# A change to a kernel

A Trainium2 kernel in Tile. Each change is traced through the code before it is run; then its result is given, and at the end why.

## The inputs

From the reference program:

~~~python
D_MODEL = 1024
BATCH = 1
SEQ = 256
DEPTH = 2
N_MIXERS = 2
N_A_LAYERS = (DEPTH + 1) // 2
N_B_LAYERS = DEPTH // 2
N_VRES = max(N_B_LAYERS - 1, 0)
D_FF = 2816
CHUNK = 128
D_SGU = 2 * D_MODEL
SGU_GROUPS = 16
SGU_GROUP_DIM = D_SGU // SGU_GROUPS
RWKV_HEAD = 64
RWKV_HEADS = D_MODEL // RWKV_HEAD
DECAY_LORA = 64
AAA_LORA = 64
MV_LORA = 32
GATE_LORA = 160
GN_EPS = 64e-5
LN_EPS = 1e-5
DN_ALPHA = (2 * DEPTH) ** 0.25
DN_BETA = (8 * DEPTH) ** -0.25
kernel_name = "hybrid_sgu_rwkv7_macaron_deepnorm"
_first_inputs = setup_inputs
_narrow_inputs = setup_inputs
~~~

The reference program's inputs, by name, type and shape:

~~~text
x: float32 [1, 256, 1024]
ln_g: float32 [2, 3, 1024]
ln_b: float32 [2, 3, 1024]
ffn_w_in: float32 [2, 2, 1024, 5632]
ffn_w_out: float32 [2, 2, 2816, 1024]
sgu_w_in: float32 [1, 1024, 4096]
sgu_b_in: float32 [1, 4096]
sgu_ln_g: float32 [1, 2048]
sgu_ln_b: float32 [1, 2048]
sgu_w_sp: float32 [1, 16, 128, 128]
sgu_b_sp: float32 [1, 16, 128]
sgu_w_out: float32 [1, 2048, 1024]
rwkv_mu: float32 [1, 6, 1024]
rwkv_w_rkv: float32 [1, 3, 1024, 1024]
rwkv_w0: float32 [1, 1024]
rwkv_w1: float32 [1, 1024, 64]
rwkv_w2: float32 [1, 64, 1024]
rwkv_a0: float32 [1, 1024]
rwkv_a1: float32 [1, 1024, 64]
rwkv_a2: float32 [1, 64, 1024]
rwkv_v0: float32 [0, 1024]
rwkv_v1: float32 [0, 1024, 32]
rwkv_v2: float32 [0, 32, 1024]
rwkv_g1: float32 [1, 1024, 160]
rwkv_g2: float32 [1, 160, 1024]
rwkv_k_k: float32 [1, 1024]
rwkv_k_a: float32 [1, 1024]
rwkv_r_k: float32 [1, 16, 64]
rwkv_gn_g: float32 [1, 1024]
rwkv_gn_b: float32 [1, 1024]
rwkv_w_o: float32 [1, 1024, 1024]
~~~

## The kernel

This version passes the check below. Parts that the changes do not touch are left out, as marked.

~~~python
import contextlib
import math
import numpy as np
import concourse.bacc as bacc
import concourse.bass as bass
import concourse.tile as tile
from concourse import mybir
from concourse.bass_utils import run_bass_kernel_spmd
F32 = mybir.dt.float32
F32R = mybir.dt.float32r
AF = mybir.ActivationFunctionType
ALU = mybir.AluOpType
AX = mybir.AxisListType
PSUM = bass.MemoryType.PSUM
DRAM = bass.MemoryType.DRAM
PE = mybir.EngineType.PE
SP = mybir.EngineType.SP
ENG = {PE, SP}
P = 128
D = 1024
# ... lines 21 to 36 left out
def consts():
    i = np.arange(P)
    same = (i[:, None] // 64) == (i[None, :] // 64)
    tri = (same & (i[:, None] <= i[None, :])).astype(np.float32)
    s, t = (i % 64)[:, None], np.arange(64)[None, :]
    mask = np.concatenate([(s < t), (s <= t)], 1).astype(np.float32)
# ... lines 43 to 48 left out
class Stream:
# ... lines 50 to 54 left out
        self.behind = ()
        self.ring = [None] * (N_W + N_WX)
    def add(self, parts):
# ... lines 58 to 111 left out
        self.behind = pair
    def get(self, i):
        return self.done[i]
class Builder:
# ... lines 116 to 137 left out
    def flush(self):
# ... lines 139 to 141 left out
    def after(self, inst, other):
        self.tc.add_manual_dep(inst.ins, other.ins.name, NOSYNC, reason="slot")
# ... lines 144 to 159 left out
        ps = self.tpb()
        for n in ns:
            self.nc.tensor.matmul(ps[:, :n], lhsT=self.ones[:, 0:P], rhs=self.ones[:, :n], start=True, stop=True)
    def s4(self, name, dt=F32, x=False):
        self.n += 1
        if x:
            return self.xpool.tile([P, 1024], dt, tag="s4x", name=f"{name}_{self.n}", bufs=2 * N_WX)
        return self.sp.tile([P, 1024], dt, tag="s4", name=f"{name}_{self.n}")
    def small(self, name, shape, dt=F32, bufs=2):
        return self.sm.tile(shape, dt, tag=name, name=name, bufs=1 if name in ONCE or name[-1] in "01" else bufs)
    def bank(self, pool, tag, name):
        return pool.tile([P, 512], F32, tag=tag, name=name)
    def mmb(self):
        return self.bank(self.mmp, "mm", "mm")
    def tpb(self):
        return self.bank(self.tp, "tp", "tp")
    def accb(self):
        return self.bank(self.accp, "acc", "acc")
    def mm3(self, out, lh, ll, rh, rl, start, stop):
        mm = self.nc.tensor.matmul
        i = mm(out, lhsT=lh, rhs=rh, start=start, stop=False)
        mm(out, lhsT=lh, rhs=rl, start=False, stop=False)
        mm(out, lhsT=ll, rhs=rh, start=False, stop=stop)
# ... lines 183 to 185 left out
        return i, self.nc.vector.tensor_tensor(l, src, h.bitcast(F32), op=ALU.subtract)
    def transpose8(self, src, evac, qs=(0, 1)):
# ... lines 188 to 221 left out
    def layer_norm(self, acc, x, c, gb, store=None):
        nc = self.nc
        y = self.s4("y")
        st = self.small("st", [P, 2, 6])
# ... lines 226 to 264 left out
        st = {}
        def go(m, us):
            def f():
                if m not in st:
                    st[m] = self.mmb()
                self.proj(st[m], m, xs()[m], key, us)
                if us[-1] == 3:
                    done(m, st[m])
# ... lines 273 to 278 left out
        st = {}
        def go(u, m):
            def f():
                if m not in st:
                    st[m] = self.mmb()
                self.proj(st[m], m, xs()[m], key, [u])
                if u == 3:
                    done(m, st[m])
# ... lines 287 to 293 left out
        st = {}
        def go(us):
            def f():
                if not st:
                    st[0] = self.mmb()
                self.proj(st[0], m, xs()[m], key, us)
                if us[-1] == 3:
                    done(m, st[0])
# ... lines 302 to 306 left out
    def ffn(self, i, j, S, hooks=(), store=None):
# ... lines 308 to 315 left out
        st = {"xs": [None, None], "h": {}, "hT": {}, "n": [0, 0]}
        def cm(m):
            def f():
                st["xs"][m] = self.to_cm(S["x"][m])
# ... lines 320 to 323 left out
            def f(m, ps):
                if c not in st["h"]:
                    st["h"][c] = self.s4("h")
                hb = st["h"][c]
                o = m * 512
                nc.scalar.activation(hb[:, o + 256:o + 512], ps[:, 0:256], AF.Silu)
                nc.vector.tensor_tensor(hb[:, o:o + 256], hb[:, o + 256:o + 512], ps[:, 256:512], op=ALU.mult)
# ... lines 331 to 356 left out
            def f():
                S["x"][m] = self.layer_norm(st["acc"][m], S["x"][m], 0.5 / ALPHA, st["gb"], store and store[m])
            return f
        def gb():
# ... lines 361 to 402 left out
    def sgu(self, S):
# ... lines 404 to 412 left out
        st = {"xs": [None, None], "p": {}, "pT": {}, "u": {}, "n": [0, 0], "bc": {}}
        def cm(m):
            def f():
                st["xs"][m] = self.to_cm(S["x"][m])
# ... lines 417 to 439 left out
            def f(m, ps):
                h, s = p // 2, slice((p % 2) * 512, (p % 2) * 512 + 512)
                v = st["v"][m][h][:, s]
                nc.vector.tensor_tensor(v, ps, st["bv"][h][:, s], op=ALU.add)
                nc.scalar.activation(v, v, AF.Gelu)
                nc.vector.bn_stats(st["vst"][m][:, p, :], v)
            return f
        def vln(m, h):
            def f():
                if h == 0:
                    st["vmom", m] = self.moments(st["vst"][m], LN_EPS)
                mv, rs = st["vmom", m]
                v = st["v"][m][h]
                self.affine(v, mv, rs, st["g"][h], st["b"][h], v)
            return f
        def wspT(h):
            def f():
                def evac(q, ps):
                    nc.scalar.copy(st["wT"][h][:, q * 512:q * 512 + 512], ps)
                self.transpose8(st["wsp"][h], evac)
# ... lines 460 to 466 left out
            def f(m, ps):
                if (p, 0) not in st["u"]:
                    t = self.s4("u")
                    for mm in range(2):
                        st["u"][p, mm] = t[:, mm * 512:mm * 512 + 512]
                u = st["u"][p, m]
                h, s = p // 2, slice((p % 2) * 512, (p % 2) * 512 + 512)
                nc.vector.tensor_tensor(u, ps, st["bu"][h][:, s], op=ALU.add)
                nc.scalar.activation(u, u, AF.Gelu)
            return f
        def M(p):
# ... lines 478 to 493 left out
            def f():
                for m in range(2):
                    ps = self.tpb()
                    for i in range(4):
                        nc.tensor.transpose(ps[:, i * P:i * P + P], st["u"][p, m][:, i * P:i * P + P], self.ident)
                    t = self.s4("pT", F32R)
                    self.split(t[:, 0:512], t[:, 512:1024], ps)
                    st["pT"][p, m] = t
            return f
        def O(p, i, m):
            def f():
                t = st["pT"][p, m]
                n0 = st["n"][m]
                wh, wl = self.w(("so", 4 * p + i))
                for n in range(2):
                    s = slice(n * 512, n * 512 + 512)
                    self.mm3(st["acc"][m][n], t[:, i * P:i * P + P], t[:, 512 + i * P:512 + i * P + P],
                             wh[:, s], wl[:, s], n0 == 0, n0 == 15)
                st["n"][m] += 1
            self.op(f, ("so", 4 * p + i))
        def ln(m):
            def f():
                S["x"][m] = self.layer_norm(st["acc"][m], S["x"][m], 1.0 / ALPHA, st["gb"])
            return f
        def gb():
# ... lines 519 to 565 left out
    def rwkv(self, S):
        nc = self.nc
        a = {k[5:]: v for k, v in self.a.items() if k.startswith("rwkv_")}
        V, G, A = nc.vector, nc.gpsimd, nc.scalar
        mm = nc.tensor.matmul
        rw = lambda n, h, m: ("rw", n, h, m if {(n, 0), (n, 1)} & NATIVE else 0)
        for n in range(3):
            for h in range(2):
                for m in range(2):
                    self.def_cols(rw(n, h, m), a["w_rkv"][0, n], [h * 512])
                    if (n, m) in NATIVE:
                        self.native.add(rw(n, h, m))
        for k in range(8):
            self.def_rows(("rwo", k), a["w_o"][0, k * P:(k + 1) * P, :])
        st = {"xs": {}, "E": {}, "kk": [None, None], "kp": [None, None], "a": [None, None],
              "R": [None, None], "KB": [None] * 4, "KBT": {}, "A": {}, "VU": [None] * 4, "vb": [None, None],
              "sg": [None, None], "Y": {}, "o": {}, "xf": [None, None], "xx": [None, None]}
        def loads():
            for n in ("tri", "mask"):
                nc.sync.dma_start(getattr(self, n), self.a["c_" + n])
            mu = st["mu"] = self.small("mu", [48, P])
            nc.sync.dma_start(mu, a["mu"][0].rearrange("n (k p) -> (n k) p", p=P))
# ... lines 588 to 591 left out
            for n, b0 in (("w2", "w0"), ("a2", "a0")):
                t = self.s4(n)
                nc.sync.dma_start(t[:64, :], a[n][0])
                nc.sync.dma_start(t[64:65, :], a[b0])
                st[n] = t
        def start():
            mu, w = st["mu"], st["w1a1"]
            w4 = w.rearrange("p (k i e) -> p k i e", k=8, i=2)
            ps = self.tpb()
            nc.tensor.transpose(ps[:, :48], mu, self.ident[:48, :48])
            muT = self.small("muT", [P, 48])
# ... lines 603 to 605 left out
            for k in range(8):
                for i in range(2):
                    c = (3 + i) * 8 + k
                    A.activation(wm4[:, k, i, :], w4[:, k, i, :], AF.Copy, scale=muT[:, c:c + 1])
            st["mu"], st["w1a1"] = muT, (w, wm)
        def lora_g():
            st["g1"] = []
            for q in range(2):
                t = self.s4("g1")
                nc.sync.dma_start(t[:, :640].rearrange("p (k e) -> p k e", k=4),
                                  a["g1"][0, q * 512:q * 512 + 512, :].rearrange("(k p) e -> p k e", p=P))
                st["g1"].append(t)
        def lora_g2():
            t = self.s4("g2")
            nc.sync.dma_start(t, a["g2"][0, 0:P, :])
            t2 = self.s4("g2b")
            nc.sync.dma_start(t2[:32, :], a["g2"][0, P:160, :])
            st["g2"] = (t, t2)
        def params(*names):
            def f():
                for n in names:
                    src = a[n][0].rearrange("h j -> (h j)") if n == "r_k" else a[n][0]
                    st[n] = self.bcast(src, n)
            return f
        half = lambda q: slice(q * 512, q * 512 + 512)
        def cm(m, q):
            def f():
                if q == 0:
                    st["xf"][m], st["xx"][m] = self.s4("xf"), self.s4("xx")
                xf, xx = st["xf"][m], st["xx"][m]
                self.transpose8(S["x"][m], lambda q, ps: A.copy(xf[:, half(q)], ps), (q,))
                x3 = xf.rearrange("p (k t) -> p k t", k=8)
                d3 = xx.rearrange("p (k t) -> p k t", k=8)
                k = slice(q * 4, q * 4 + 4)
                V.tensor_tensor(d3[:, k, 1:P], x3[:, k, 0:P - 1], x3[:, k, 1:P], op=ALU.subtract)
                if m == 0:
                    V.tensor_scalar(d3[:, k, 0:1], x3[:, k, 0:1], -1.0, None, op0=ALU.mult)
                else:
                    p3 = st["xf"][0].rearrange("p (k t) -> p k t", k=8)
                    V.tensor_tensor(d3[:, k, 0:1], p3[:, k, P - 1:P], x3[:, k, 0:1], op=ALU.subtract)
            return f
# ... lines 647 to 654 stand in the diff
                    t = st["mix", n, m] = self.s4("mix", x=True)
                    if n > 2 or (n, m) in NATIVE:
                        st["xs"][n, m] = t
                    else:
                        st["xs"][n, m] = self.s4("mh", F32R, x=True), self.s4("ml", F32R, x=True)
                t, xs = st["mix", n, m], st["xs"][n, m]
                mix(n, m, q, t)
                if isinstance(xs, tuple):
                    self.split(xs[0][:, half(q)], xs[1][:, half(q)], t[:, half(q)])
            return f
        def lora1(m):
            def f():
                ps = self.tpb()
                for i, x in enumerate((st["xf"][m], st["xx"][m])):
                    for k in range(8):
                        s = slice(k * P, k * P + P)
                        mm(ps[:, :P], lhsT=st["w1a1"][i][:, s], rhs=x[:, s], start=i + k == 0, stop=i + k == 8)
                th, ah = self.small(f"th{m}", [65, P]), self.small(f"ah{m}", [65, P])
                V.memset(th[64:65, :], 1.0)
                V.memset(ah[64:65, :], 1.0)
                A.activation(th[:64, :], ps[:64, :P], AF.Tanh)
                A.copy(ah[:64, :], ps[64:128, :P])
                st["th", m], st["ah", m] = th, ah
            return f
        def lora2(m, n, name, th):
            def f():
                if n == 0:
                    st[name, m] = self.s4(name)
                ps = self.accb()
                mm(ps, lhsT=st[th, m], rhs=st[name][:65, half(n)], start=True, stop=True)
                A.activation(st[name, m][:, half(n)], ps, AF.Sigmoid)
            return f
        def decay(m, n):
            def f():
                if n == 0:
                    st["E"][m] = [self.s4(e) for e in ("Ep", "Em", "Ex")]
                Ep, Em, Ex = st["E"][m]
                s = half(n)
                ps = self.accb()
                mm(ps, lhsT=self.tri, rhs=st["w2", m][:, s], start=True, stop=True)
                A.activation(Ep[:, s], ps, AF.Exp, scale=-KAPPA)
                A.activation(Em[:, s], ps, AF.Exp, scale=KAPPA)
            return f
        def decay_x(m):
            def f():
                Ep, Em, Ex = st["E"][m]
                for c in range(2):
                    r = c * 64
                    DX.dma_start(Ex[r + 1:r + 64, :], Ep[r:r + 63, :])
                    DX.dma_start(Ex[r:r + 1, :], a_one)
            return f
        def decay_w(m):
            def f():
                if m == 0:
                    st["wc"] = self.small("wc", [P, 4, 8])
                for c in range(2 - m):
                    ch = 2 * m + c
                    DW.dma_start(self.dW[ch:ch + 1, :], st["E"][m][0][c * 64 + 63:c * 64 + 64, :])
                    DW.dma_start(st["wc"][:, ch, :], self.dW[ch].rearrange("(k p) -> p k", p=P))
            return f
        def kdone(h):
            def f(m, ps):
                if h == 0:
                    st["kk"][m], st["kp"][m] = self.s4("kk"), self.s4("kp")
                s = slice(h * 512, h * 512 + 512)
                V.tensor_tensor(st["kk"][m][:, s], ps, st["k_k"][:, s], op=ALU.mult)
                A.copy(st["kp"][m][:, s], ps)
            return f
        heads = lambda t: t.rearrange("p (h j) -> p h j", j=64)
        per_head = lambda t, n=NH: t.unsqueeze(2).broadcast_to([P, n, 64])
        def kprep(m, h):
            def f():
                s = half(h)
                kk, kp, at = st["kk"][m][:, s], st["kp"][m][:, s], st["a2", m][:, s]
# ... lines 729 to 731 left out
                A.activation(sq, kk, AF.Square)
                ss = self.small("ss", [P, 8])
                V.tensor_reduce(ss, heads(sq), axis=AX.X, op=ALU.add)
                V.tensor_scalar(ss, ss, 1e-24, None, op0=ALU.max)
                rn = self.rsqrt(ss, 8)
                V.scalar_tensor_tensor(sq, at, -1.0, st["k_a"][:, s], op0=ALU.add, op1=ALU.mult)
                V.scalar_tensor_tensor(kp, sq, 1.0, kp, op0=ALU.add, op1=ALU.mult)
                V.tensor_tensor(heads(kk), heads(kk), per_head(rn, 8), op=ALU.mult)
                V.tensor_tensor(at, at, kk, op=ALU.mult)
            return f
        lo, hi = slice(0, 64), slice(64, 128)
        def zb(m, h):
            def f():
                s = half(h)
                Ep, Em, Ex = st["E"][m]
                st["Z", m], st["B", m] = st["kk"][m], st["a2", m]
                kk, bt = st["Z", m][:, s], st["B", m][:, s]
                V.scalar_tensor_tensor(kk, kk, -1.0, Ex[:, s], op0=ALU.mult, op1=ALU.mult)
                V.tensor_tensor(bt, bt, Em[:, s], op=ALU.mult)
            return f
        def kn(m, h):
            def f():
                st["K", m] = st["E"][m][1]
                k = st["K", m][:, half(h)]
                V.tensor_tensor(k, st["kp"][m][:, half(h)], k, op=ALU.mult)
            return f
        def kb(m):
            def f():
                kn, bn = st["K", m], st["B", m]
                k0 = self.s4("KB")
                st["KB"][2 * m] = k0
                G.dma_start(k0[lo, :], kn[lo, :])
                G.dma_start(k0[hi, :], bn[lo, :])
                if m == 0:
                    k1 = self.s4("KB")
                    st["KB"][1] = k1
                    G.dma_start(k1[hi, :], kn[hi, :])
                    G.dma_start(k1[lo, :], bn[hi, :])
            return f
        def rdone(h):
# ... lines 772 to 782 stand in the diff
        def vdone(h):
            def f(m, ps):
                if h == 0:
                    st["vb"][m] = self.s4("vb")
                A.copy(st["vb"][m][:, h * 512:h * 512 + 512], ps)
            return f
        def vu(m, c):
            def f():
                t = st["VU"][2 * m + c] = self.s4("VU")
                r = slice(c * 64, c * 64 + 64)
                A.copy(t[r, :], st["vb"][m][r, :])
            return f
        def bonus(m, n):
            def f():
                if n == 0:
                    st["v", m], st["vb"][m] = st["vb"][m], self.s4("vb")
                v, vb = st["v", m][:, half(n)], st["vb"][m][:, half(n)]
                V.tensor_tensor(heads(vb), heads(v), per_head(st["R"][m][1][:, n * 8:n * 8 + 8], 8), op=ALU.mult)
                V.tensor_tensor(vb, vb, st["gn_b"][:, half(n)], op=ALU.add)
            return f
        def stash(m):
            def f():
                G.dma_start(self.dX[m], S["x"][m])
            return f
        def unstash(m):
            def f():
                S["x"][m] = self.s4("x")
                nc.sync.dma_start(S["x"][m], self.dX[m])
            return f
        def cm_zr(m, z, q):
            def f():
                if z == 0 and q == 0:
                    st["ZR", m] = [self.s4("ZR", x=True) for q in range(2)]
                src = st["R"][m][0] if z else st["Z", m]
                def evac(q, ps):
                    A.copy(st["ZR", m][q].rearrange("p (b c z t) -> p b c z t", b=4, c=2, z=2)[:, :, :, z, :],
                           ps.rearrange("p (b c t) -> p b c t", b=4, c=2))
                self.transpose8(src, evac, (q,))
            return f
        def cm_kb(m, i, q):
            def f():
                if i == 1 and q == 0:
                    st["KBT", m] = [self.s4("KBT") for q in range(2)]
                def evac(q, ps):
                    t = st["KBT", m][q].rearrange("p (b x) -> p b x", b=4)
                    for c in range(2):
                        o = c * P + 64 * (c ^ i)
                        A.copy(t[:, :, o:o + 64], ps.rearrange("p (b x) -> p b x", b=4)[:, :, c * 64:c * 64 + 64])
                self.transpose8(st["KB"[i], m], evac, (q,))
# ... lines 832 to 844 stand in the diff
                        pp = slice(e * 64, e * 64 + 64)
                        o = (pr % 4) * 256 + c * P
                        ob = o + 64 * (1 - c)
# ... lines 848 to 863 stand in the diff
                ch = 2 * m + c
                if q == 0:
                    st["A"][ch] = [self.s4("A", x=m == 0) for e in range(2)]
                ps = [self.tpb() for e in range(2)]
                for i in range(4):
                    for e in range(2):
                        pp = slice(e * 64, e * 64 + 64)
                        o = i * 256 + c * P
                        mm(ps[e][:, i * P:i * P + P], lhsT=st["KBT", m][q][pp, o:o + P],
                           rhs=st["ZR", m][q][pp, o:o + P], start=True, stop=True, tile_position=(e * 64, 0))
                for e in range(2):
                    masked(st["A"][ch][e][:, q * 512:q * 512 + 512], ps[e], self.mask)
            return f
        def inv_eye():
            st["H"] = self.s4("H")
# ... lines 879 to 885 stand in the diff
                    st["T1"] = self.small("T1", [P, 256])
# ... lines 887 to 953 stand in the diff
        class Chunk:
            def __init__(c_, ch):
                c_.ch, c_.m, c_.c = ch, ch // 2, ch % 2
                c_.vh = slice(c_.c * 64, c_.c * 64 + 64)
                c_.uh = slice((1 - c_.c) * 64, (1 - c_.c) * 64 + 64)
            def zr(c_, h, z):
                pr = h // 2
                o = (pr % 4) * 256 + c_.c * P + z * 64
                return st["ZR", c_.m][pr // 4][par(h), o:o + 64]
            def at(c_, h, z, rows):
                o = (h // 2) * P + z * 64
                return st["A"][c_.ch][h % 2][rows, o:o + 64]
# ... lines 966 to 984 stand in the diff
                if c_.ch:
                    S0 = st["S", c_.ch]
                    for h in range(NH):
                        mm(st["Y"][c_.m][h % 2][c_.vh, col(h)], lhsT=c_.zr(h, 1), rhs=S0[par(h), col(h)],
                           start=h < 2, stop=True, tile_position=((h % 2) * 64, c_.c * 64), skip_group_check=True)
            def u(c_):
                ps = self.tpb()
                for h in range(NH):
                    o = (c_.c * 8 + h // 2) * 64
                    mm(ps[par(h), col(h)], lhsT=st["Hf"][c_.m][par(h), o:o + 64], rhs=c_.X[par(h), col(h)],
                       start=True, stop=True, tile_position=((h % 2) * 64, (h % 2) * 64))
                vr = st["VU"][c_.ch].rearrange("p (b e i) -> p b e i", b=8, e=2)
                pr = ps.rearrange("p (b i) -> p b i", b=8)
                A.copy(vr[c_.uh, :, 0, :], pr[0:64])
                V.tensor_copy(vr[c_.uh, :, 1, :], pr[64:128])
            def s(c_):
                ps = self.tpb()
                for h in range(NH):
                    mm(ps[par(h), col(h)], lhsT=st["KB"][c_.ch][:, h * 64:h * 64 + 64], rhs=c_.vu(h),
                       start=True, stop=True, tile_position=(0, (h % 2) * 64))
                S1 = st["S", c_.ch + 1] = self.small("S", [P, 512])
                wc = st["wc"][:, c_.ch, :].unsqueeze(2).broadcast_to([P, 8, 64])
                s3, p3 = S1.rearrange("p (b i) -> p b i", b=8), ps.rearrange("p (b i) -> p b i", b=8)
                if c_.ch:
                    V.tensor_tensor(S1, ps, st["S", c_.ch], op=ALU.add)
                    V.tensor_tensor(s3, s3, wc, op=ALU.mult)
                else:
                    V.tensor_tensor(s3, p3, wc, op=ALU.mult)
            def y(c_):
                for h in range(NH):
                    mm(st["Y"][c_.m][h % 2][c_.vh, col(h)], lhsT=c_.at(h, 1, slice(None)), rhs=c_.vu(h),
                       start=h < 2 and c_.ch == 0, stop=True, tile_position=(0, c_.c * 64), skip_group_check=True)
        def lora_g1(m):
            def f():
                t = st["xs"][5, m]
                ps = self.tpb()
                for k in range(8):
                    mm(ps[:, :160], lhsT=t[:, k * P:k * P + P], rhs=st["g1"][k // 4][:, (k % 4) * 160:(k % 4) * 160 + 160],
                       start=k == 0, stop=k == 7)
                gs = self.small(f"gs{m}", [P, 160])
                A.activation(gs, ps[:, :160], AF.Sigmoid)
                ps = self.tpb()
                nc.tensor.transpose(ps[:, 0:P], gs[:, 0:P], self.ident)
                nc.tensor.transpose(ps[0:32, P:2 * P], gs[:, P:160], self.ident)
                gT = self.small(f"gT{m}", [P, 2 * P])
                A.copy(gT[:, 0:P], ps[:, 0:P])
                A.copy(gT[0:32, P:2 * P], ps[0:32, P:2 * P])
                st["gT", m] = gT
            return f
        def gate(m, n):
            def f():
# ... lines 1036 to 1038 left out
                s = slice(n * 512, n * 512 + 512)
                ps = self.tpb()
                mm(ps, lhsT=gT[:, 0:P], rhs=st["g2"][0][:, s], start=True, stop=False)
                mm(ps, lhsT=gT[0:32, P:2 * P], rhs=st["g2"][1][:32, s], start=False, stop=True)
                A.copy(st["g", m][:, s], ps)
            return f
        def outn(m, e):
            def f():
# ... lines 1047 to 1051 left out
                s1 = self.small("sa", [P, 8])
                V.tensor_reduce(s1, Y, axis=AX.X, op=ALU.add)
                V.tensor_scalar(s1, s1, 1.0 / 64, None, op0=ALU.mult)
                V.tensor_tensor(yn, Y, per_head(s1, 8), op=ALU.subtract)
                A.activation(q, yn, AF.Square)
                s2 = self.small("sb", [P, 8])
                V.tensor_reduce(s2, q, axis=AX.X, op=ALU.add)
                V.tensor_scalar(s2, s2, 1.0 / 64, GN_EPS, op0=ALU.mult, op1=ALU.add)
                rs = self.rsqrt(s2, 8)
                V.tensor_tensor(yn, yn, per_head(rs, 8), op=ALU.mult)
            return f
        def outg(m, n):
            def f():
                s = slice(n * 512, n * 512 + 512)
                yn = st["yc", m][:, s]
                V.tensor_tensor(yn, yn, st["gn_g"][:, s], op=ALU.mult)
                V.tensor_tensor(yn, yn, st["vb"][m][:, s], op=ALU.add)
                V.tensor_tensor(st["on", m][:, s], yn, st["g", m][:, s], op=ALU.mult)
            return f
        def out_cm(m, q):
            def f():
                if q == 0:
                    st["o"][m] = self.s4("xh", F32R), self.s4("xl", F32R)
                    st["acc", m] = [self.accb() for n in range(2)]
                h, l = st["o"][m]
                self.transpose8(st["on", m], lambda q, ps: self.split(h[:, half(q)], l[:, half(q)], ps), (q,))
            return f
        def O(k, m):
            def f():
                h, l = st["o"][m]
                wh, wl = self.w(("rwo", k))
                for n in range(2):
                    s = slice(n * 512, n * 512 + 512)
                    self.mm3(st["acc", m][n], h[:, k * P:k * P + P], l[:, k * P:k * P + P], wh[:, s], wl[:, s],
                             k == 0, k == 7)
            return f
        def ln(m):
            def f():
                S["x"][m] = self.layer_norm(st["acc", m], S["x"][m], 1.0 / ALPHA, st["gb"])
            return f
# ... lines 1092 to 1098 stand in the diff
            key = rw(n, h, m)
            us = [2 * i, 2 * i + 1]
            done = (rdone, kdone, vdone)[n](h)
            def f():
                if (key, m) not in acc:
                    acc[key, m] = self.mmb()
                self.proj(acc[key, m], m, st["xs"][n, m], key, us)
                if i == 1:
                    done(m, acc[key, m])
            return f
        for n, c in enumerate("RKV"):
            for h in range(2):
                for m in range(2):
                    for i in range(2):
                        t = f"{c}{h}{m}{i}"
                        ops[t] = proj_part(n, h, m, i)
                        keys[t] = [(rw(n, h, m), 2 * i), (rw(n, h, m), 2 * i + 1)]
# ... lines 1116 to 1129 stand in the diff
                })
                for q in range(2):
                    ops[f"sc{m}{i}{q}"] = scores(m, i, q)
            for k in range(8):
                ops[f"O{k}{m}"] = O(k, m)
                keys[f"O{k}{m}"] = [("rwo", k)]
        for c in C:
            for n in ("av", "x", "rs", "u", "s", "y"):
                ops[f"{n}{c.ch}"] = getattr(c, n)
        for i in range(31):
            ops[f"i{i}"] = inv_step(i)
        for n in ("k_k", "k_a", "r_k", "gn_b", "gn_g"):
            ops["p:" + n] = params(n)
        ops.update({"iload": inv_load, "ih": inv_eye, "iout": inv_out, "hz": inv_zero, "g1": lora_g, "g2": lora_g2, "gb": gb,
                    "xw": lambda: self.extra("w")})
        def emit(started):
# ... lines 1146 to 1150 left out
            for t in ORDER.split():
                if t == "flush":
                    self.flush()
                else:
                    self.op(ops[t], *keys.get(t, ()))
            self.late = ops["ln1"]
        return (loads, start), emit
def body(tc, nc, stages, **a):
    with contextlib.ExitStack() as es:
# ... lines 1160 to 1166 left out
        for n in ("ident", "tri", "mask"):
            setattr(b, n, pools["cp"].tile([P, P], F32, name=n))
        b.mhalf = pools["cp"].tile([P, 16], F32, name="mhalf")
        nc.vector.memset(b.mhalf, -0.5)
        silu = b.small("silu", [P, 16])
        nc.scalar.activation(silu, b.mhalf, AF.Silu)
# ... lines 1173 to 1183 stand in the diff
        es.enter_context(tc.manual_schedule(engines=ENG))
        for m in range(2):
            S["x"].append(b.s4("x"))
        nc.sync.dma_start(S["x"][0][:, 0:512], x[0][:, 0:512])
        nc.sync.dma_start(b.ident, a["c_ident"])
        nc.sync.dma_start(S["x"][0][:, 512:D], x[0][:, 512:D])
        def rest():
            for h in range(2):
                nc.sync.dma_start(S["x"][1][:, h * 512:h * 512 + 512], x[1][:, h * 512:h * 512 + 512])
        if "rwkv" in stages:
            hooks, emit = b.rwkv(S)
        for s, t in zip(stages, stages[1:] + type(stages)([None])):
            if s[0] == "f":
                b.ffn(int(s[1]), int(s[2]), S, hooks if t == "rwkv" else (), None if t else o)
            elif s == "sgu":
                b.sgu(S)
            else:
                emit(s != stages[0])
        b.flush()
        b.extra("w")
# ... lines 1204 to 1217 stand in the diff
NATIVE = {(0, 0), (0, 1), (2, 0), (2, 1)}
STAGES = ("f00", "sgu", "f01", "f10", "rwkv", "f11")
def kernel(**inputs):
    arrays = {k: np.asarray(v) for k, v in inputs.items()}
    arrays = {k: v for k, v in arrays.items() if v.size}
# ... lines 1223 to 1233 left out
~~~

## The check

Each version is built for the chip and then run in the instruction-level simulator with its race detector on. The run must end, and the outputs must be finite and agree with the reference within bounds. A version can fail by a data race, a semaphore race, a deadlock, NaN or inf, wrong values, a read of memory that it has not written, or a refusal by the build. The simulator fills memory that was never written with NaN and refuses most reads of bytes that still belong to an earlier tile. Tile gives a tile its slot at its first write; tiles of one tag take their slots in the order in which the code first writes them, while other ready work may be reordered; a deadlock over slots is found when the kernel is built.

## Change 1, to the kernel above

~~~diff
--- before.py
+++ after.py
@@ -647,8 +647,8 @@
         def mix(n, m, q, out):
             for k in range(4 * q, 4 * q + 4):
                 s = slice(k * P, k * P + P)
-                V.scalar_tensor_tensor(out[:, s], st["xx"][m][:, s], st["mu"][:, n * 8 + k:n * 8 + k + 1],
-                                       st["xf"][m][:, s], op0=ALU.mult, op1=ALU.add)
+                behind(V.scalar_tensor_tensor(out[:, s], st["xx"][m][:, s], st["mu"][:, n * 8 + k:n * 8 + k + 1],
+                                              st["xf"][m][:, s], op0=ALU.mult, op1=ALU.add))
         def mix_in(n, m, q):
             def f():
                 if q == 0:
@@ -772,11 +772,20 @@
             def f(m, ps):
                 if h == 0:
                     st["R"][m] = (st["E"][m][0], self.small(f"bonus{m}", [P, NH]))
-                R, bo = st["R"][m]
-                rk = self.s4("rk")[:, 0:512]
-                s = slice(h * 512, h * 512 + 512)
-                V.tensor_tensor(R[:, s], ps, st["E"][m][0][:, s], op=ALU.mult)
-                V.tensor_tensor(rk, ps, st["kp"][m][:, s], op=ALU.mult)
+                    st["rk", m] = self.s4("rk")
+                s = half(h)
+                A.copy(st["rk", m][:, s], ps)
+            return f
+        def rmul(m, h):
+            def f():
+                R, s = st["R"][m][0], half(h)
+                behind(V.tensor_tensor(R[:, s], st["rk", m][:, s], R[:, s], op=ALU.mult))
+            return f
+        def rbonus(m, h):
+            def f():
+                s = half(h)
+                rk, bo = st["rk", m][:, s], st["R"][m][1]
+                V.tensor_tensor(rk, rk, st["kp"][m][:, s], op=ALU.mult)
                 V.tensor_tensor(rk, rk, st["r_k"][:, s], op=ALU.mult)
                 V.tensor_reduce(bo[:, h * 8:h * 8 + 8], heads(rk), axis=AX.X, op=ALU.add)
             return f
@@ -832,13 +841,14 @@
             return f
         def masked(out, ps, mask):
             n = mask.shape[1]
-            V.tensor_tensor(out.rearrange("p (h t) -> p h t", t=n), ps.rearrange("p (h t) -> p h t", t=n),
-                            mask.unsqueeze(1).broadcast_to([P, 512 // n, n]), op=ALU.mult)
+            behind(V.tensor_tensor(out.rearrange("p (h t) -> p h t", t=n), ps.rearrange("p (h t) -> p h t", t=n),
+                                   mask.unsqueeze(1).broadcast_to([P, 512 // n, n]), op=ALU.mult))
         def ab(m, c):
             def f():
-                if c == 0:
-                    st["Aab", m] = self.s4("Aab")
-                t = st["Aab", m]
+                if c == 0 and m == 0:
+                    st["D"], st["Aof"] = self.s4("D"), self.s4("Aof")
+                b0 = (m * 16 + c * 8) * 32
+                D, Of = (st[k][:, b0:b0 + 256] for k in ("D", "Aof"))
                 ps = self.tpb()
                 for pr in range(8):
                     for e in range(2):
@@ -848,16 +858,13 @@
                         mm(ps[pp, pr * 64:pr * 64 + 64], lhsT=st["KBT", m][pr // 4][pp, ob:ob + 64],
                            rhs=st["ZR", m][pr // 4][pp, o:o + 64], start=True, stop=True,
                            tile_position=(e * 64, e * 64))
-                masked(t[:, half(c)], ps, self.mask[:, 0:64])
-                if c == 0:
-                    return
-                t3 = t.rearrange("p (b z) -> p b z", z=64)
-                for blk in range(2):
-                    for e in range(2):
-                        b0 = blk * 64 + e * 32 + m * 16
-                        r0 = e * 64 + blk * 32
-                        DA.dma_start(self.dA[b0:b0 + 16].rearrange("b s t -> s b t"),
-                                    t3[r0:r0 + 32, :, blk * 32:blk * 32 + 32])
+                p3 = ps.rearrange("p (b t) -> p b t", b=8)
+                for out, k in ((Of, 32), (D, 0)):
+                    V.tensor_tensor(out.rearrange("p (b t) -> p b t", b=8), p3[:, :, k:k + 32],
+                                    self.mask[:, k:k + 32].unsqueeze(1).broadcast_to([P, 8, 32]), op=ALU.mult)
+                for e in range(2):
+                    r = slice(e * 64 + 32, e * 64 + 64)
+                    A.copy(D[r, :], Of[r, :])
             return f
         def scores(m, c, q):
             def f():
@@ -879,7 +886,7 @@
             nc.sync.dma_start(st["H"], a_eye.partition_broadcast(P))
         def inv_load():
             st["M"] = self.s4("M")
-            DI.dma_start(st["M"], self.dA.rearrange("b s t -> b (s t)"))
+            V.transpose(st["M"].rearrange("p (s t) -> p t s", s=32), st["D"].rearrange("p (b t) -> p t b", b=32))
         def inv_step(s):
             def f():
                 if s == 0:
@@ -887,67 +894,65 @@
                 M3, H3 = (st[k].rearrange("p (s t) -> p s t", s=32) for k in "MH")
                 n = 31 - s
                 hv, tv = H3[:, 0:s + 1, s + 1:32], st["T1"][:, :(s + 1) * n].rearrange("p (s t) -> p s t", t=n)
-                V.tensor_tensor(tv, H3[:, 0:s + 1, s:s + 1].broadcast_to([P, s + 1, n]),
-                                M3[:, s:s + 1, s + 1:32].broadcast_to([P, s + 1, n]), op=ALU.mult)
-                V.tensor_tensor(hv, hv, tv, op=ALU.add)
-            return f
+                behind(V.tensor_tensor(tv, H3[:, 0:s + 1, s:s + 1].broadcast_to([P, s + 1, n]),
+                                       M3[:, s:s + 1, s + 1:32].broadcast_to([P, s + 1, n]), op=ALU.mult))
+                st["step"] = V.tensor_tensor(hv, hv, tv, op=ALU.add)
+            return f
+        def behind(inst):
+            if st.get("step"):
+                self.after(inst, st["step"])
+                st["step"] = inst
         def inv_zero():
             st["Hf"] = [self.s4("Hf", x=True) for m in range(2)]
             for t in st["Hf"]:
-                V.memset(t, 0.0)
+                G.memset(t, 0.0)
         def inv_out():
-            Mt, Ht = st["M"], st["H"]
-            M3, H3 = (t.rearrange("p (s t) -> p s t", s=32) for t in (Mt, Ht))
-            q = DO
-            q.dma_start(self.dH.rearrange("b s t -> b (s t)"), Ht)
-            V.tensor_copy(M3[0:64], H3[0:64].rearrange("p s t -> p t s"))
-            Hf = st["Hf"]
-            q.dma_start(self.dG.rearrange("b s t -> b (s t)"), Mt[0:64, :])
-            Gt = self.s4("G")
-            st["G"] = Gt
-            def back(m, blk, e):
-                b0 = blk * 64 + e * 32 + m * 16
-                r0 = e * 64 + blk * 32
-                q.dma_start(
-                    Hf[m].rearrange("p (b t) -> p b t", t=64)[r0:r0 + 32, :, blk * 32:blk * 32 + 32],
-                    self.dH[b0:b0 + 16].rearrange("b s t -> s b t"))
-            for e in range(2):
-                q.dma_start(Gt.rearrange("p (b t) -> p b t", t=32)[e * 64:e * 64 + 32],
-                            self.dG[e * 32:e * 32 + 32].rearrange("b s t -> s b t"))
-            for m in range(2):
-                for blk in range(2):
+            H = st["H"]
+            st["G"] = self.s4("G")
+            behind(V.transpose(st["G"].rearrange("p (b s) -> p s b", b=32), H.rearrange("p (s t) -> p s t", s=32)))
+            st["step"] = None
+            st["Hd"] = self.s4("Hd")
+            V.transpose(st["Hd"].rearrange("p (b t) -> p t b", b=32), H.rearrange("p (s t) -> p t s", s=32))
+        def inv_fill(m):
+            def f():
+                for blk in (1, 0):
                     for e in range(2):
-                        back(m, 1 - blk, e)
+                        r = slice(e * 64 + blk * 32, e * 64 + blk * 32 + 32)
+                        out = st["Hf"][m].rearrange("p (b t) -> p b t", t=64)[r, :, blk * 32:blk * 32 + 32]
+                        src = st["Hd"][r, m * 512:m * 512 + 512].rearrange("p (b t) -> p b t", t=32)
+                        (V.tensor_copy if m and e else A.copy)(out, src)
+            return f
         def offdiag(m):
             def f():
                 if m == 0:
                     st["Q"] = self.s4("Q")
                 Q = st["Q"]
-                ps = self.tpb()
+                ps = self.accb()
                 for b in range(16):
                     for e in range(2):
                         r0, q0 = e * 64, e * 64 + 32
-                        mm(ps[q0:q0 + 32, b * 32:b * 32 + 32], lhsT=st["Aab", m][r0:r0 + 32, b * 64 + 32:b * 64 + 64],
+                        mm(ps[q0:q0 + 32, b * 32:b * 32 + 32], lhsT=st["Aof"][r0:r0 + 32, (m * 16 + b) * 32:(m * 16 + b) * 32 + 32],
                            rhs=st["G"][r0:r0 + 32, (m * 16 + b) * 32:(m * 16 + b) * 32 + 32], start=True, stop=True,
                            tile_position=(r0, q0))
                 for e in range(2):
                     q0 = e * 64 + 32
-                    A.copy(Q[q0:q0 + 32, m * 512:m * 512 + 512], ps[q0:q0 + 32, :])
+                    (A.copy if e else V.tensor_copy)(Q[q0:q0 + 32, m * 512:m * 512 + 512], ps[q0:q0 + 32, :])
             return f
         def offdiag2(m):
             def f():
                 Q = st["Q"]
-                ps = self.tpb()
+                ps = self.accb()
                 for b in range(16):
                     for e in range(2):
                         q0, d0 = e * 64 + 32, e * 64
                         mm(ps[d0:d0 + 32, b * 32:b * 32 + 32], lhsT=Q[q0:q0 + 32, m * 512 + b * 32:m * 512 + b * 32 + 32],
-                           rhs=st["Hf"][m][q0:q0 + 32, b * 64 + 32:b * 64 + 64], start=True, stop=True,
+                           rhs=st["Hd"][q0:q0 + 32, (m * 16 + b) * 32:(m * 16 + b) * 32 + 32], start=True, stop=True,
                            tile_position=(q0, d0))
                 for e in range(2):
                     d0 = e * 64
-                    V.tensor_copy(st["Hf"][m].rearrange("p (b t) -> p b t", t=64)[d0:d0 + 32, :, 32:64],
-                                  ps[d0:d0 + 32, :].rearrange("p (b t) -> p b t", t=32))
+                    (A.copy if e else V.tensor_copy)(
+                        st["Hf"][m].rearrange("p (b t) -> p b t", t=64)[d0:d0 + 32, :, 32:64],
+                        ps[d0:d0 + 32, :].rearrange("p (b t) -> p b t", t=32))
             return f
         par = lambda h: slice((h % 2) * 64, (h % 2) * 64 + 64)
         col = lambda h: slice((h // 2) * 64, (h // 2) * 64 + 64)
@@ -966,19 +971,18 @@
             def vu(c_, h, rows=slice(None)):
                 return st["VU"][c_.ch][rows, h * 64:h * 64 + 64]
             def av(c_):
-                ps = self.mmb()
+                c_.ps = self.mmb()
                 for h in range(NH):
-                    mm(ps[par(h), col(h)], lhsT=c_.at(h, 0, c_.vh), rhs=c_.vu(h, c_.vh), start=True, stop=True,
-                       tile_position=(c_.c * 64, (h % 2) * 64))
-                X = c_.X = self.small("X", [P, 512])
-                A.copy(X, ps)
+                    mm(c_.ps[par(h), col(h)], lhsT=c_.at(h, 0, c_.vh), rhs=c_.vu(h, c_.vh), start=h < 2, stop=c_.ch == 0,
+                       tile_position=(c_.c * 64, (h % 2) * 64), skip_group_check=True)
             def x(c_):
                 if c_.ch:
-                    ps, S0 = self.mmb(), st["S", c_.ch]
+                    S0 = st["S", c_.ch]
                     for h in range(NH):
-                        mm(ps[par(h), col(h)], lhsT=c_.zr(h, 0), rhs=S0[par(h), col(h)], start=True, stop=True,
-                           tile_position=((h % 2) * 64, (h % 2) * 64))
-                    V.tensor_tensor(c_.X, c_.X, ps, op=ALU.add)
+                        mm(c_.ps[par(h), col(h)], lhsT=c_.zr(h, 0), rhs=S0[par(h), col(h)], start=False, stop=True,
+                           tile_position=((h % 2) * 64, (h % 2) * 64), skip_group_check=True)
+                c_.X = self.small("X", [P, 512])
+                A.copy(c_.X, c_.ps)
             def rs(c_):
                 if c_.c == 0:
                     st["Y"][c_.m] = [self.accb() for e in range(2)]
@@ -1092,7 +1096,7 @@
         def gb():
             st["gb"] = self.load_gb(1, 1)
         a_eye, a_one = self.a["c_eye32"][0], self.a["c_one"]
-        DX, DW, DA, DI, DO = A, nc.sync, G, A, nc.sync
+        DX, DW = nc.sync, nc.sync
         C = [Chunk(ch) for ch in range(4)]
         ops, keys, acc = {}, {}, {}
         def proj_part(n, h, m, i):
@@ -1116,14 +1120,14 @@
         for m in range(2):
             ops.update({f"l1_{m}": lora1(m), f"dc{m}": decay_x(m), f"dw{m}": decay_w(m), f"kb{m}": kb(m), f"st{m}": stash(m),
                         f"un{m}": unstash(m), f"g1_{m}": lora_g1(m), f"ln{m}": ln(m), f"od{m}": offdiag(m),
-                        f"oe{m}": offdiag2(m)})
+                        f"oe{m}": offdiag2(m), f"hf{m}": inv_fill(m)})
             for i in range(2):
                 t = f"{m}{i}"
                 for n, c in ((0, "R"), (1, "K"), (2, "V"), (5, "G")):
                     ops[f"mix{c}" + t] = mix_in(n, m, i)
                 ops.update({
                     "cm" + t: cm(m, i), "lw" + t: lora2(m, i, "w2", "th"), "la" + t: lora2(m, i, "a2", "ah"),
-                    "dec" + t: decay(m, i), "kp" + t: kprep(m, i), "zb" + t: zb(m, i), "kn" + t: kn(m, i),
+                    "dec" + t: decay(m, i), "kp" + t: kprep(m, i), "zb" + t: zb(m, i), "kn" + t: kn(m, i), "rm" + t: rmul(m, i), "rb" + t: rbonus(m, i),
                     "cB" + t: cm_kb(m, 1, i), "cK" + t: cm_kb(m, 0, i), "cZ" + t: cm_zr(m, 0, i),
                     "cR" + t: cm_zr(m, 1, i), "ab" + t: ab(m, i), "vu" + t: vu(m, i), "bo" + t: bonus(m, i),
                     "oc" + t: out_cm(m, i), "ga" + t: gate(m, i), "on" + t: outn(m, i), "og" + t: outg(m, i),
@@ -1173,11 +1177,8 @@
         b.ones = b.small("X", [P, 512])
         nc.vector.memset(b.ones, 1.0)
         dp = pool("dp", 1, space=DRAM)
-        b.dA = dp.tile([P, 32, 32], F32, name="dA")
-        b.dH = dp.tile([P, 32, 32], F32, name="dH")
         b.dW = dp.tile([4, 1024], F32, name="dW")
         b.dX = dp.tile([2, P, 1024], F32, name="dX")
-        b.dG = dp.tile([64, 32, 32], F32, name="dG")
         x = a["x"].rearrange("b (m p) d -> (b m) p d", p=P)
         o = a["out"].rearrange("b (m p) d -> (b m) p d", p=P)
         S = {"x": []}
@@ -1204,14 +1205,14 @@
         b.run(rest)
         b.ext.close()
 ORDER = """
-p:k_k cm00 cm01 l1_0 lw00 mixK00 flush mixK01 K000 K001 cm10 cm11 la00 lw01 dec00 p:k_a dec01 dc0 mixK10 p:gn_g
-l1_1 mixV00 la01 la10 lw10 mixK11 K010 kp00 K011 lw11 zb00 kp10 K100 K101 kp01 dec10 zb01 cZ00 K110 hz cB00 dw0
-dec11 dc1 K111 zb10 la11 kp11 mixV01 V000 kn10 cB10 mixR00 mixG00 cB01 mixR01 V001 g1 zb11 ih kn11 kn00 cZ01 p:r_k
-ab00 R000 mixG01 cZ10 R001 cZ11 cB11 ab01 cR00 mixR10 V100 ab10 ab11 iload i0 g1_0 mixG10 R100 i1 i2 i3 R101 dw1
-mixV10 p:gn_b kn01 i4 cR01 i5 st0 mixG11 mixV11 V010 cK00 sc000 V011 i6 i7 i8 rs0 i9 kb1 g2 cK10 cK11 i10 i11 V101
-g1_1 cK01 i12 i13 i14 sc001 V110 i15 sc010 i16 kb0 V111 i17 mixR11 i18 i19 i20 i21 i22 i23 i24 i25 st1 vu00 sc011
-i26 i27 ga00 i28 i29 av0 vu01 x0 i30 iout R010 od0 od1 oe0 bo00 oe1 bo01 u0 gb R011 s0 R110 cR10 av1 vu10 x1 R111
-u1 rs1 ga01 s1 cR11 sc100 y0 vu11 sc101 y1 av2 sc110 x2 rs2 u2 sc111 un0 on00 on01 og00 y2 bo10 s2 av3 ga10 og01 x3
+p:k_k cm00 cm01 l1_0 lw00 mixK00 flush mixK01 K000 K001 cm10 cm11 la00 lw01 dec00 p:k_a dec01 mixK10
+l1_1 mixV00 la01 la10 lw10 mixK11 dc0 K010 kp00 K011 lw11 zb00 kp10 K100 st0 K101 st1 kp01 dec10 zb01 cZ00 K110 cB00 dw0
+dec11 dc1 K111 zb10 la11 kp11 mixV01 V000 kn10 cB10 mixR00 mixG00 cB01 mixR01 V001 zb11 ih kn11 kn00 cZ01
+ab00 R000 mixG01 cZ10 R001 cZ11 cB11 ab01 mixR10 rm00 mixR11 ab10 ab11 iload i0 i1 cR00 R100 i2 i3 cK00 i4 i5 i6
+cK10 V100 i7 i8 kn01 i9 cK01 V101 i10 i11 R101 i12 i13 i14 hz R010 i15 i16 rm01 cR01 i17 i18 i19 i20 sc000 R011 i21 i22 i23
+cK11 i24 i25 rs0 kb1 R110 i26 i27 i28 i29 i30 iout vu00 od0 od1 hf0 sc001 oe0 oe1 hf1 p:r_k g1 g2 sc010 av0 x0 R111 u0 sc011 kb0
+mixV10 s0 g1_0 mixV11 vu01 mixG10 av1 x1 rs1 V010 u1 mixG11 V011 s1 rm10 cR10 rm11 p:gn_b V110 y0 p:gn_g cR11 sc100 y1 V111 rb00 rb01 sc101 vu10 av2 x2 rs2
+gb g1_1 bo00 bo01 u2 vu11 ga00 on00 on01 sc110 ga01 s2 sc111 rb10 rb11 un0 og00 y2 bo10 av3 og01 x3 ga10
 rs3 u3 ga11 bo11 y3 oc00 O00 O10 on10 on11 oc01 O20 un1 og10 O30 og11 xw O40 O50 O60 O70 oc10 ln0 oc11 O01 O11 O21
 O31 O41 O51 O61 O71
 """
~~~

### Trace

1. Hunks, in order.
- `mix`: DVE op wrapped in `behind`.
- `rdone`: copies PSUM into a full-width `rk` tile; new `rmul`, `rbonus`.
- `masked`: wrapped in `behind`.
- `ab`: `Aab` and the `dA` DMAs give way to s4 tiles `D` and `Aof`.
- `inv_load`, `inv_out`: DRAM shuffles become `V.transpose`; new tile `Hd`.
- `inv_step`: keeps `st["step"]`. `inv_zero`: memset on GpSimd. New `inv_fill`.
- `offdiag`, `offdiag2`: banks move from tag `tp` to `acc`; operands become `Aof` and `Hd`.
- `av`, `x`: one `mm` bank accumulates both products; one copy to `X`.
- Queues: `DX` becomes sync; `DA`, `DI`, `DO` are removed.
- Op table gains `hf`, `rm`, `rb`. The DRAM tiles `dA`, `dH`, `dG` go. `ORDER` is rewritten.

2. `behind`: is it defined when `mix` first runs? It is a closure of `rwkv`, bound before any op executes. `st.get("step")` is None until `i0`, so earlier mixes add no edge. Afterwards each edge points from a later DVE instruction to an earlier one in code order, which cannot by itself close a cycle.

3. `ab` indices. For m=0, c=0: `b0 = 0`. For m=0, c=1: `b0 = 256`. For m=1, c=1: `b0 = 24*32 = 768`, ending at 1024. `Of` takes columns 32..63 of each 64-wide block and `D` takes 0..31. Rows 0..31 of `D` hold the strict diagonal block. Rows 32..63 of `D` come out zero under the mask and are then replaced by `A.copy(D[r, :], Of[r, :])`, which holds the second diagonal block. Rows 0..31 of `Aof` hold the off-diagonal block that `offdiag` reads at `r0:r0 + 32`. Values agree with the old layout.

4. Transposes. The Trainium skill's page on VectorE says the DVE transposes independent 32x32 blocks. With input view `p t b` and output view `p t s`, block t gives M[32g+b, s, t] = D[32g+s, b, t]: one 32x32 matrix per partition. For `G`, G[32g+t, b, s] = H of b at (s, t), the transpose the old `dG` path made. For `Hd`, Hd[32g+s, b, t] = H of b at (s, t). Partition order changes from (blk, e, m, b) to (e, blk, m, b), and every consumer uses the new order. Whether the builder takes these strided views is not shown by a printed line.

5. `inv_fill` and `offdiag2`. For m=1, `Hd[r, 512:1024]` is 16 blocks of 32 and goes to the diagonal slots of `Hf[1]`. `oe` writes columns 32..63 of rows `d0:d0 + 32`, disjoint from the diagonal fills. `rhs=st["Hd"][q0:q0 + 32, ...]` is the lower diagonal block that `Hf` held before. `hz` precedes `hf0`; `u0` follows `hf1`. GpSimd memset on SBUF is legal.

6. `rmul`. `R` is the `Ep` tile, overwritten in place. `R000`/`R001` precede `rm00`, `R100`/`R101` precede `rm01`, `R010`/`R011` precede `rm10`, `R110`/`R111` precede `rm11`. `rbonus` needs `r_k`, `kp` and `rk`; `p:r_k` comes before `rb00`. `bo00` follows `rb01`, and `bo10` follows `rb11`. These close.

7. `av` and `x` in one bank. `start=h < 2` clears quadrants 0-1 for h=0 and 2-3 for h=1; other heads use other columns, find clear bits and overwrite. `x` then adds where bits are set, so the arithmetic holds. A question remains over row tiles: `av1` has row position 64 for all heads, while `x1` h=0 has row position 0 into the same partitions 0..63. The Trainium skill's PSUM page warns that two TensorE writes from different row tiles into one bank and quadrant can collide. h=14 of `av1` and h=0 of `x1` are two matmuls apart. No printed line adds a wait between them: `x1` waits on `S`, which comes from `s0`, before `av1`. This is a possible fault that depends on timing.

8. `acc` and `mm` slots. `od` and `oe` banks are drained by their own copies, and `Y[0]` is first written at `rs1`, after them. `R110` stays open across `av0`, `x0` until `R111`: two `mm` banks live. The old order held two as well, and a third use there was `x1`. Pool sizes for `s4` are left out, so no sum of slots is possible.

9. `ORDER` as a list of producers. Does each reader still have its writer? `kb1`, `kb0`, `iload`, `ih`, `hz`, `iout`, `g1`, `g2`, `gb`, all `vu`, `sc`, `bo`, `ga`, `og`, `st0`, `st1`, `un0`, `un1` appear. `dw0` appears at the end of line 2. The old order had `R101 dw1`. The new text has `R101 i12 i13 i14 hz`, and `dw1` is in none of its lines; `dc1` is there, `dw1` is not.

10. What `dw1` did. `decay_w(m)` runs `for c in range(2 - m)` with `ch = 2 * m + c`. For m=0: ch=0 and ch=1, filling `wc[:, 0, :]` and `wc[:, 1, :]`. For m=1: ch=2 only, filling `wc[:, 2, :]` from row 63 of chunk 2's `Ep`. No hunk touches `decay_w`, and no other printed line writes `st["wc"]`. The op is still in the table as `f"dw{m}"`, but the loop of `emit` visits `for t in ORDER.split()` only. The printed body of `emit` names no such call; its lines 1146 to 1150 are left out and precede the loop, where `st["E"][1]` does not yet exist.

11. Who reads `wc[:, 2, :]`? By hand: `s0` reads ch=0, written. `s1` reads ch=1, written. `s2` is in line 8 after `ga01`; it takes `st["wc"][:, 2, :]` and runs `V.tensor_tensor(s3, s3, wc, op=ALU.mult)` into `st["S", 3]`. Those eight columns of a [P, 4, 8] tile were never written. If the read itself were let through, the multiply would carry the NaN fill into S, then `x3` and `rs3` would carry it into chunk 3's X and Y and so into the output. `s3` is not in the order, so `wc[:, 3, :]` is never needed.

12. Weighing. The missing `dw1` is met on every schedule: `s2` reads bytes nothing writes, and nothing ahead of it fails with certainty. The row-tile overlap of step 7 at `av1`/`x1` is earlier but only possible; slot deadlock cannot be judged from the printed lines. The forecast is a read of never-written memory at `s2`, which would show as NaN if the read itself were let through.

Verdict before the run: it reads memory that it has not written, or goes out of bounds (chance of passing: 4 in 100).

### Result

The version failed with a data race.

~~~text
PsumBankConflict: PSUM bank conflict (core 0): PE WRITE(mm_6914) and the earlier PE WRITE(mm_6914) both use PSUM bank 5, partitions 0-31, and nothing orders them: the earlier instruction is PE instruction #3790 and engine PE is only synchronized with PE instructions through #3773. PSUM collision: two Tensor Engine matmuls from different row tiles (stationary operands at SBUF partitions 64 and 0, tiling mode 64x64) write the same PSUM bank quadrant (partitions 0-63 and 0-63) without ordering. The PE array runs different row tiles of one tiling mode concurrently; on trn2 this is NRT error 1004 (PSUM_COLLISION) at 4 or more fp32 columns per matmul and silently wrong sums at 1-2 columns.
Prior Instruction I-6929 :  PE Matmult out=[dt.float32@mm_6914_set+448:[[512, 64], [1, 64]]] in=[dt.float32@VU_207_6907_set+66432:[[1024, 64], [1, 64]], dt.float32@A_202_6783_set+66432:[[1024, 64], [1, 64]]] start_tensor_calc=False stop_tensor_calc=False tile_size=(64, 64) tile_position=(64, 0) 
Current Instruction I-6931 :  PE Matmult out=[dt.float32@mm_6914_set:[[512, 64], [1, 64]]] in=[dt.float32@S_6884_set:[[512, 64], [1, 64]], dt.float32@ZR_170_6132_set+128:[[1024, 64], [1, 64]]] start_tensor_calc=False stop_tensor_calc=True tile_size=(64, 64) tile_position=(0, 0) 
~~~

## Trying a fix

Step 7 found the reported race: I-6929 is `av1` h=14, written at row tile 64, and I-6931 is `x1` h=0 at row tile 0, both into `mm_6914`. Step 10's missing `dw1` is a second fault. Putting `s0`, `s1`, `s2` between each `av` and `x` makes the wait on S cover `av`.

~~~diff
--- before.py
+++ after.py
@@ -1208,10 +1208,10 @@
 p:k_k cm00 cm01 l1_0 lw00 mixK00 flush mixK01 K000 K001 cm10 cm11 la00 lw01 dec00 p:k_a dec01 mixK10
 l1_1 mixV00 la01 la10 lw10 mixK11 dc0 K010 kp00 K011 lw11 zb00 kp10 K100 st0 K101 st1 kp01 dec10 zb01 cZ00 K110 cB00 dw0
-dec11 dc1 K111 zb10 la11 kp11 mixV01 V000 kn10 cB10 mixR00 mixG00 cB01 mixR01 V001 zb11 ih kn11 kn00 cZ01
+dec11 dc1 dw1 K111 zb10 la11 kp11 mixV01 V000 kn10 cB10 mixR00 mixG00 cB01 mixR01 V001 zb11 ih kn11 kn00 cZ01
 ab00 R000 mixG01 cZ10 R001 cZ11 cB11 ab01 mixR10 rm00 mixR11 ab10 ab11 iload i0 i1 cR00 R100 i2 i3 cK00 i4 i5 i6
 cK10 V100 i7 i8 kn01 i9 cK01 V101 i10 i11 R101 i12 i13 i14 hz R010 i15 i16 rm01 cR01 i17 i18 i19 i20 sc000 R011 i21 i22 i23
 cK11 i24 i25 rs0 kb1 R110 i26 i27 i28 i29 i30 iout vu00 od0 od1 hf0 sc001 oe0 oe1 hf1 p:r_k g1 g2 sc010 av0 x0 R111 u0 sc011 kb0
-mixV10 s0 g1_0 mixV11 vu01 mixG10 av1 x1 rs1 V010 u1 mixG11 V011 s1 rm10 cR10 rm11 p:gn_b V110 y0 p:gn_g cR11 sc100 y1 V111 rb00 rb01 sc101 vu10 av2 x2 rs2
-gb g1_1 bo00 bo01 u2 vu11 ga00 on00 on01 sc110 ga01 s2 sc111 rb10 rb11 un0 og00 y2 bo10 av3 og01 x3 ga10
+mixV10 g1_0 mixV11 vu01 mixG10 av1 s0 x1 rs1 V010 u1 mixG11 V011 rm10 cR10 rm11 p:gn_b V110 y0 p:gn_g cR11 sc100 y1 V111 rb00 rb01 sc101 vu10 av2 s1 x2 rs2
+gb g1_1 bo00 bo01 u2 vu11 ga00 on00 on01 sc110 ga01 sc111 rb10 rb11 un0 og00 y2 bo10 av3 s2 og01 x3 ga10
 rs3 u3 ga11 bo11 y3 oc00 O00 O10 on10 on11 oc01 O20 un1 og10 O30 og11 xw O40 O50 O60 O70 oc10 ln0 oc11 O01 O11 O21
 O31 O41 O51 O61 O71
~~~

Each `x` waits for DVE's S, DVE waits for the `s` matmuls, and these now follow `av` on the in-order PE, so both row tiles are ordered and the shared bank stays. `dw1` fills `wc[:, 2, :]` before `rm10` overwrites `Ep`. The risk is that `KB` tiles live longer, with pool sizes unprinted; `kb0`, `mixG11`, `sc111` and `rb11` release s4 tiles in between, so a slot deadlock is unlikely. Later faults may still be hidden. Chance of passing: 72 in 100.

The patched version passed the check.

The run confirms that the patched order builds and passes; it was not run on a chip. The patch cures the fault: `av` and `x` still share a bank, and S supplies the wait. It gives up issuing `s0`, `s1` and `s2` ahead of `av1`, `av2` and `av3`, so S is formed later. Moving `s0` alone, and `dw1` alone, were tested by no run. That slots suffice was argued in the forecast without pool sizes. Of the ops that it names, only `sc111` and `rb11` stand in a stretch over which an `s` op was moved, that of `s2`. `kb0` stands before the old place of `s0`, and `mixG11` stands after the new place of `s0` and before the old place of `s1`.

## Why change 1 failed

The rule comes from the Trainium skill's page on PSUM and from the message: two TensorE writes from different row tiles of one tiling mode into one PSUM bank and quadrant need an order that the program supplies. Different columns do not help. Before the change `x` wrote a tile of its own and the sum was made by `V.tensor_tensor(c_.X, c_.X, ps, op=ALU.add)`, so the two row positions of `av` and `x` never met in one tile.

The second fault has its own rule: bytes of a tile that a multiply such as the one of `s2` reads need a writer that is issued. Standing in the table does not issue an op: `ORDER` must name it, or another line must call for it, as `self.late = ops["ln1"]` takes up `ln1`.

The hazard also exists on a chip: the skill page reports error 1004 for such writes at 4 or more fp32 columns, and these matmuls have 64.

The trace in hindsight. Step 7 found the real pair and correctly found no wait between them, then closed with "a possible fault that depends on timing". That was the error. The missing order is fixed by the code, and the check runs with a race detector.

Step 12 carried the error on: it called the overlap "earlier but only possible" and put `s2` first, claiming that "nothing ahead of it fails with certainty". `ORDER` has `av1 x1` ahead of `s2`, so the PSUM fault is met first. Step 7 also stopped at chunk 1. By the same arithmetic `av2` with the odd heads of `x2`, and `av3` with the even heads of `x3`, had the hazard; no run showed these two.

Steps 9 to 11, on the missing `dw1`, hold against the code: `wc[:, 2, :]` has no other printed writer. That second fault did not show because the run ended earlier. The patched version lacks it, since `dw1` now follows `dc1`; no run shows it by itself.

To carry over. When a change merges two groups of tiled matmuls into one PSUM bank, compare the row position of every matmul pair of one tiling mode that writes the same quadrant. If they differ and no wait or explicit drain ahead of the later matmul covers the earlier one, treat it as a certain race, not a matter of timing. A wait that covers only work issued before the earlier one, as the wait of `x1` on `S` did, does not order the pair.
